# A change to a kernel

A Trainium2 kernel in Tile. Each change is traced through the code before it is run; then its result is given, and at the end why.

## The inputs

From the reference program:

~~~python
D_MODEL = 2048
BATCH = 1
SEQ = 256
DEPTH = 2
ATTN_WIDTH = D_MODEL // 2
DIFF_HEAD_DIM = 64
DIFF_HEADS = ATTN_WIDTH // (2 * DIFF_HEAD_DIM)
S5_WIDTH = D_MODEL // 2
S5_GROUP = 16
S5_GROUPS = S5_WIDTH // S5_GROUP
S5_STATE = 64
IN_WIDTH = 3 * ATTN_WIDTH + S5_WIDTH
MIX_WIDTH = ATTN_WIDTH + S5_WIDTH
Q_BLOCK = 128
RWKV_HEAD = 64
RWKV_HEADS = D_MODEL // RWKV_HEAD
DECAY_LORA = 96
AAA_LORA = 96
GATE_LORA = 256
D_FF = -(-8 * D_MODEL // (3 * 256)) * 256
N_EVEN = (DEPTH + 1) // 2
N_ODD = DEPTH // 2
RMS_EPS = 1e-6
GN_EPS = 64e-5
F32 = jnp.float32
kernel_name = "hybrid_diffattn_s5_rwkv7_sandwich"
~~~

The reference program's inputs, by name, type and shape:

~~~text
x: float32 [1, 256, 2048]
norm_gains: float32 [2, 4, 2048]
ev_w_in: float32 [1, 2048, 4096]
ev_lambda_qk: float32 [1, 4, 64]
ev_attn_subln: float32 [1, 128]
ev_s5_lambda_re: float32 [1, 64, 64]
ev_s5_lambda_im: float32 [1, 64, 64]
ev_s5_log_dt: float32 [1, 64]
ev_s5_b_re: float32 [1, 64, 64, 16]
ev_s5_b_im: float32 [1, 64, 64, 16]
ev_s5_c_re: float32 [1, 64, 16, 64]
ev_s5_c_im: float32 [1, 64, 16, 64]
ev_s5_d: float32 [1, 64, 16]
ev_s5_w_glu: float32 [1, 1024, 1024]
ev_w_out: float32 [1, 2048, 2048]
od_mu: float32 [1, 6, 2048]
od_w_r: float32 [1, 2048, 2048]
od_w_k: float32 [1, 2048, 2048]
od_w_v: float32 [1, 2048, 2048]
od_w0: float32 [1, 2048]
od_w1: float32 [1, 2048, 96]
od_w2: float32 [1, 96, 2048]
od_a0: float32 [1, 2048]
od_a1: float32 [1, 2048, 96]
od_a2: float32 [1, 96, 2048]
od_g1: float32 [1, 2048, 256]
od_g2: float32 [1, 256, 2048]
od_k_k: float32 [1, 2048]
od_k_a: float32 [1, 2048]
od_r_k: float32 [1, 32, 64]
od_ln_w: float32 [1, 2048]
od_ln_b: float32 [1, 2048]
od_w_o: float32 [1, 2048, 2048]
ffn_w_gate: float32 [2, 2048, 5632]
ffn_w_up: float32 [2, 2048, 5632]
ffn_w_down: float32 [2, 5632, 2048]
~~~

## The kernel

This version passes the check below. Parts that the changes do not touch are left out, as marked.

~~~python
import math
from contextlib import ExitStack, contextmanager
import numpy as np
import concourse.bass as bass
import concourse.tile as tile
from concourse import mybir
F32 = mybir.dt.float32
F32R = mybir.dt.float32r
BF16 = mybir.dt.bfloat16
I32 = mybir.dt.int32
AF = mybir.ActivationFunctionType
ALU = mybir.AluOpType
PSUM = bass.MemoryType.PSUM
DRAM = bass.MemoryType.DRAM
P = 128
T = 256
DM = 2048
KD = DM // P
DFF = 5632
KF = DFF // P
CB = 8
NBLK = 6208
GP = 4
NG = 16 // GP
C = 64
NC_ = T // C
LC = 32
HP = 1000
# ... lines 29 to 43 left out
XP = 20000
# ... lines 45 to 47 left out
NW = DM // 512
NF = DFF // 512
LO, LW, LD = 10, 14, 12
TR = 6
PINNED = (mybir.EngineType.Activation, mybir.EngineType.DVE, mybir.EngineType.Pool)
# ... lines 53 to 117 left out
    at, off = {}, 0
    for n, a in parts:
        at[n] = (off, a.shape[1])
# ... lines 121 to 161 left out
def _pack_weights(order, i):
    w = {n: np.asarray(f(i), np.float32) for n, f in WEIGHTS.items()}
    out = np.zeros((NBLK // CB, P, CB, P), np.float32)
    for b, (n, k, m) in enumerate(order):
        s = w[n][k * P:(k + 1) * P, m * P:(m + 1) * P]
        out[b // CB, :s.shape[0], b % CB, :s.shape[1]] = s
    return out.reshape(NBLK // CB, P, CB * P)
class Prog:
    def __init__(self, ctx, tc, d, layouts, dbg=None, stop=99):
        self.tc, self.nc, self.d, self.lay = tc, tc.nc, d, layouts
        self.dbg_fn, self.stop = dbg, stop
        self.n = 0
        self.strict, self.xw = False, []
# ... lines 175 to 181 stand in the diff
        self.sp = E(tc.tile_pool(name="sp", bufs=2))
        self.psg = E(tc.tile_pool(name="psg", bufs=3, space=PSUM))
        self.psa = E(tc.tile_pool(name="psa", bufs=2, space=PSUM))
        self.psb = E(tc.tile_pool(name="psb", bufs=3, space=PSUM))
        self.dp = E(tc.tile_pool(name="dp", bufs=1, space=DRAM))
        self.order = []
        self.wcur = None
        with self.tc.high_priority(offset=50000):
# ... lines 190 to 212 left out
    def slot(self, tag, bufs, dt=F32, shape=None, pool=None):
        return (pool or self.pp).tile(shape or [P, 8, T], dt, tag=tag, name=self.nm(tag), bufs=bufs)
    def arr(self, tag, bufs, n, dt=F32, pool=None):
# ... lines 216 to 228 left out
    def tmp(self, tag, shape=None, dt=F32):
        shape = shape or [P, T]
        n = math.prod(shape[1:])
        tag = self.alias.get(tag, tag)
        bufs, kb = self.TMP[tag]
        assert n <= kb * 256, (tag, shape)
        return (self.sp if tag in ("n", "ts") else self.pp).tile(shape, dt, tag=tag, name=self.nm(tag), bufs=bufs)
    def pg(self):
        return self.psg.tile([P, 512], F32, tag="pg", name=self.nm("pg"))
    def pa(self):
        return self.psa.tile([P, 512], F32, tag="pa", name=self.nm("pa"))
    def pb(self):
        return self.psb.tile([P, 512], F32, tag="pb", name=self.nm("pb"))
    def mm(self, out, lhsT, rhs, start=True, stop=True):
        self.pe(self.nc.tensor.matmul(out, lhsT, rhs, start=start, stop=stop))
    def warm(self, n):
        if n:
            w, ps = self.ident.bitcast(BF16), self.pa()
            for _ in range(n):
                self.pe(self.nc.tensor.matmul(ps[:, :T], w[:, :P], w, start=True, stop=True))
    def pe(self, ins):
# ... lines 250 to 277 stand in the diff
                return [self.slot(*t, F32R, [P, CB * P]) for _ in range(2)]
# ... lines 279 to 285 stand in the diff
            nc.sync.dma_start(r, self.d["wst"][c])
            if raw:
                return (r,)
            if home is not None:
                h, l = self.home(home)
# ... lines 291 to 298 stand in the diff
        self.order.append((w, k, m))
        nc = self.nc
        if b % CB == 0:
            c = b // CB
            self.wcur = self.ahead.pop(c, None) or self.chunk_load(c, raw, pool=pool, home=home)
        assert len(self.wcur) == (1 if raw else 2)
        s = slice((b % CB) * P, (b % CB) * P + P)
        return tuple(t[:, s] for t in self.wcur)
    def blocks(self, w, k, m, n=4, pool=False, home=None):
        o = len(self.order) % CB * P
        assert o + n * P <= CB * P
        for i in range(n):
            self.block(w, k, m + i, pool=pool, home=home)
        return tuple(t[:, o:o + n * P] for t in self.wcur)
    def mmb(self, ps, w, k, m, zh, zl, start, stop):
        o = ps[:, :T]
        if zl is None:
# ... lines 316 to 321 left out
    def n_outer(self, w, m, zH, zL=None, ks=None, ps=None, mid=None):
        self.lab(w + str(m // 4))
        ps = self.pg() if ps is None else ps
        ks = list(ks if ks is not None else range(len(zH)))
# ... lines 326 to 330 left out
    def tile(self, w, m, zH, zL, ks=None):
        self.lab(w + str(m // 4))
        ps = self.pg()
        ks = list(ks if ks is not None else range(len(zH)))
# ... lines 335 to 339 left out
    def k_steps(self, wm, zH, zL=None, tags="gggaabbb"):
        pss = [getattr(self, "p" + tags[a])() for a in range(len(wm))]
# ... lines 342 to 347 left out
    def k_outer(self, wm, zH, zL=None):
        for pss in self.k_steps(wm, zH, zL):
            pass
        return pss
    def hi(self):
        return self.tc.high_priority(offset=HP)
    def split(self, h, l, src, scale=None, lag=False):
        nc = self.nc
        if scale is None:
            nc.scalar.copy(h, src)
        else:
            nc.scalar.activation(h, src, AF.Copy, scale=scale)
        def rest():
            if scale is None:
                nc.vector.tensor_tensor(l, src, h.bitcast(F32), op=ALU.subtract)
            else:
                nc.vector.scalar_tensor_tensor(l, src, scale, h.bitcast(F32), op0=ALU.mult, op1=ALU.subtract)
        if lag:
            return rest
        rest()
    def rms_bc(self, acc, eps=1e-6, half=False, col=None, warm=(0, 0, 0)):
        nc = self.nc
        ps = self.pb()
# ... lines 371 to 384 left out
        for f in sorted({1.0, half}, reverse=True) if half else []:
            R = self.tmp("n")
# ... lines 387 to 397 left out
    def rms(self, ss, eps=1e-6):
        v = self.nc.vector
        s, ms, r = (self.tmp("ts", [P, 1]) for _ in range(3))
        v.tensor_reduce(s, ss, axis=mybir.AxisListType.X, op=ALU.add)
# ... lines 402 to 404 left out
    def rms_two(self, ss, msx, eps=1e-6):
        v, gp = self.nc.vector, self.nc.gpsimd
        s = self.tmp("ts", [P, 3])
        ms, r0, a, b, r1 = (self.tmp("ts", [P, 1]) for _ in range(5))
        v.tensor_reduce(s, ss, axis=mybir.AxisListType.X, op=ALU.add)
# ... lines 410 to 417 left out
    def gain(self, l, j, k):
        o = (l * 4 + j) * 16 + k
        return self.gains[:, o:o + 1]
# ... lines 421 to 423 left out
        def add(self, src, last=False):
            p, nc = self.p, self.p.nc
            sq = p.tmp("n")
            nc.scalar.activation(sq, src, AF.Square)
            if self.cur and not last:
                nc.gpsimd.tensor_tensor(self.cur[0], self.cur[0], sq, op=ALU.add)
            else:
                self.cur.append(sq)
    def halves(self, slots):
        return [t.rearrange("p a b -> p (a b)") for t in slots]
    def load_x(self, src):
        x = self.halves([self.xslots() for _ in range(2)])
        for t in range(2):
            self.nc.sync.dma_start(x[t], src[t])
        return x
    def gain_row(self, l, j, c, n=512, tag="gr"):
        t = self.tmp(tag, [P, n])
        o = (3 * l + j - 1) * DM + c
        self.nc.sync.dma_start(t, self.d["cr"][:, o:o + n])
        return t
# ... lines 444 to 448 left out
    def wide(self, w, n, zH, zL, ks, pss, nb=4, hook=None, first=True, last=True):
        ks = list(ks)
        o = [ps[:, :nb * P] for ps in pss]
        for a, k in enumerate(ks):
            self.lab(w)
            W = self.blocks(w, k, n, nb)
# ... lines 455 to 459 left out
    def skew(self, w, zH, zL, steps, late, homes=(), post=None):
        held, homes = [], list(homes)
        def piece(t, a, W):
            k, n, o, f, e = steps[a]
            self.lab(w)
            self.wmm(o[t], zH[k], zL[k], W, t, f, e)
            if e and post:
                post(t, n // 4, o[t])
        for a, (k, n, *_) in enumerate(steps):
            keep = a >= len(steps) - late
            home = homes.pop(0) if keep and homes and len(self.order) % CB == 0 else None
            self.lab(w)
            W = self.blocks(w, k, n, home=home)
            piece(0, a, W)
            yield 2
            if keep:
                held.append((a, W))
            else:
                piece(1, a, W)
                yield 2
# ... lines 480 to 493 stand in the diff
    def run(self, steps):
        for _ in steps:
            pass
    class Out:
        def __init__(self, p, m, l, j, n=NW, xs=None):
            self.p, self.m, self.l, self.j, self.xs, self.g = p, m, l, j, xs, {}
            self.ss = [p.sp.tile([P, 3, n], F32, tag=f"ss{t}", name=p.nm("ss"), bufs=1) for t in range(2)]
# ... lines 501 to 507 stand in the diff
                self.g[i] = p.gain_row(self.l, self.j, i * 512)
            g = self.g[i]
            ss, m = self.ss[t][:, :, i:i + 1], self.m[t][:, cs]
            junk = lambda: p.tmp("j", [P, 512])
            xt = None
            if self.xs is not None:
                xt = p.tmp("xt", [P, 512])
                nc.sync.dma_start(xt, self.xs[t][:, cs])
            with p.hi():
                if part is not None:
# ... lines 518 to 527 stand in the diff
    def flip(self, ps, src):
        for i in range(src.shape[1] // P):
            self.pe(self.nc.tensor.transpose(ps[:, i * P:(i + 1) * P], src[:, i * P:(i + 1) * P], self.ident))
    def half(self, tiles, k, n, t):
        return tiles[k // 8][:, k % 8:k % 8 + n, t * P:(t + 1) * P]
    def dram(self, shape):
        n = self.nm("dr")
        return self.dp.tile(shape, F32, tag=n, name=n)
    def evac_scaled(self, out, ps, R):
        with self.hi():
            self.nc.vector.tensor_tensor(out, ps, R, op=ALU.mult)
# ... lines 539 to 572 left out
    def sincos(self, x, n):
# ... lines 574 to 580 left out
        rest = 2 * math.pi - c1
# ... lines 582 to 591 left out
        ps, pc = self.sm(n), self.sm(n)
# ... lines 593 to 598 left out
        v.scalar_tensor_tensor(s, ps, 1.0, q, op0=ALU.add, op1=ALU.mult)
# ... lines 600 to 606 left out
        for _ in range(2):
            s2, c2_, ss = self.sm(n), self.sm(n), self.sm(n)
# ... lines 609 to 633 left out
        return self.tc.high_priority(offset=MID)
    def even(self):
        nc, v, gp = self.nc, self.nc.vector, self.nc.gpsimd
        with self.phase("ev"):
# ... lines 638 to 646 left out
            zH, zL = self.arr("Z", 4, 16, F32R), self.arr("Z", 4, 16, F32R)
# ... lines 648 to 653 left out
            _, R, R8 = self.rms_bc(acc.cur, half=0.125, col=r2)
# ... lines 655 to 668 left out
            def s5():
                S = [S0, self.s5_tables(cf, 1)]
# ... lines 671 to 681 left out
            def att():
                for h in range(8):
                    yield from until(lambda: len(st["qk"]) > h and st["vn"] > h // 4)
                    yield LA0
                    yield from self.attn(ce, lam, h, *st["qk"][h], st["v"][:, :, h % 4 * P:h % 4 * P + P], mH[h], mL[h], st)
                    st["att"] += 1
            def main():
                qk = {}
                for w, h in SEQ:
                    if w == "u":
                        ps = yield from self.tile("in", 24 + h, zH, zL)
                        self.evac_scaled(u[h], ps, R)
                        st["u"] += 1
                    elif w == "q":
                        q, k = self.tmp("q"), self.tmp("q")
                        ps = yield from self.tile("in", h, zH, zL)
                        self.evac_scaled(q, ps, R8)
                        ps = yield from self.tile("in", 8 + h, zH, zL)
                        self.evac_scaled(k, ps, R)
                        st["qk"].append((q, k))
                    else:
                        yield from self.values((zH, zL), 4 + h, None, "in", r2, lambda: until(lambda: st["pv"] >= 4 * h), st)
# ... lines 704 to 715 stand in the diff
                yield from first(12, 2)
                for m in range(8):
                    ps = yield from self.tile("glu", m, yH, yL)
                    with self.hi():
                        t, yg, o = self.tmp("t"), self.tmp("t"), self.tmp("t")
                        gp.tensor_tensor(yg, yH[m].bitcast(F32), yL[m].bitcast(F32), op=ALU.add)
                        nc.scalar.activation(t, ps, AF.Tanh, scale=0.5)
                        v.scalar_tensor_tensor(o, t, 1.0, yg, op0=ALU.add, op1=ALU.mult)
                        self.split(gH[m], gL[m], o, 0.5)
                yield from first(14, 2)
# ... lines 726 to 738 stand in the diff
            n = 0
            for d in main():
                n += d
                for side in sides:
                    while side[0] <= n:
                        side[0] = n + next(side[1], 1e9)
# ... lines 745 to 747 left out
    def s5_setup(self, ce):
# ... lines 749 to 751 left out
        keep = self.slot("k", 1, shape=[P, 7, n])
        lr, phi, mag, sn, cs, fr, fi = (keep[:, i] for i in range(7))
# ... lines 754 to 763 left out
        v.tensor_tensor(nre, mag, cs, op=ALU.mult)
# ... lines 765 to 778 left out
    def s5_tables(self, cf, qt):
        self.lab(f"s5t{qt}")
        nc, v, gp = self.nc, self.nc.vector, self.nc.gpsimd
        mag, sn, cs, fr, fi = cf
        NP = 8
        hs = slice(qt * NP, qt * NP + NP)
        S = self.slot("S", 2)
        flat = S.rearrange("p a b -> p (a b)")
        E = flat[:, 0:512].rearrange("p (j i s) -> p j i s", j=NP, i=2)
        M = flat[:, 512:1024].rearrange("p (j i s) -> p j i s", j=NP, i=2)
# ... lines 789 to 818 left out
        gp.tensor_tensor(g, gE, bc(mag, 2), op=ALU.mult)
        w = [self.tmp("s", [P, NP, LC]) for i in range(4)]
        gp.tensor_tensor(w[0], Ec, bc(fr, LC), op=ALU.mult)
        gp.tensor_tensor(w[1], Es, bc(fi, LC), op=ALU.mult)
        gp.tensor_tensor(w[2], Ec, bc(fi, LC), op=ALU.mult)
        gp.tensor_tensor(w[3], Es, bc(fr, LC), op=ALU.mult)
# ... lines 825 to 833 left out
    def s5_in(self, S, qt, u):
        self.lab(f"s5i{qt}")
        nc, v, gp = self.nc, self.nc.vector, self.nc.gpsimd
        NP, M = 8, S["M"]
        zsl = self.xslots if qt % 2 else self.mslots
        S["z"] = z = [zsl(shape=[P, 4, 2, NP, LC]) for _ in range(2)]
        for jj in range(NP):
# ... lines 841 to 851 left out
            for a in range(2):
                cs = slice(4 * a, 4 * a + 4)
# ... lines 854 to 856 left out
    def s5_scan(self, S, qt):
# ... lines 858 to 860 left out
        for c in range(8):
            zc = z[c // 4][:, c % 4]
            if c:
                last = z[(c - 1) // 4][:, (c - 1) % 4, :, :, LC - 1]
# ... lines 865 to 924 left out
    def attn(self, ce, lam, h, q, k, vt, oH, oL, st):
# ... lines 926 to 932 left out
        pss = [self.pa(), self.pa()]
# ... lines 934 to 938 left out
        for qt in range(2):
            nk = P * (qt + 1)
            sc = self.tmp("t2", [P, 2, T])
            mx, nm, ss, rs, r1 = (self.tmp("ts", [P, 2]) for _ in range(5))
# ... lines 943 to 967 left out
        st["pv"] += 1
        on = self.tmp("t")
        ms, mse, r2 = (self.tmp("ts", [P, 2]) for _ in range(3))
        for s in range(2):
            nc.scalar.activation(on[:, s * P:s * P + P], po[:, s * P:s * P + P], AF.Square, accum_out=ms[:, s:s + 1])
        v.tensor_scalar(mse, ms, 1.0 / 128, 1e-5, op0=ALU.mult, op1=ALU.add)
        nc.gpsimd.tensor_tensor(r2, mse, self.mhalf, op=ALU.pow)
        for s in range(2):
            nc.scalar.activation(on[:, s * P:s * P + P], po[:, s * P:s * P + P], AF.Copy, scale=r2[:, s:s + 1])
        yield LA3
        self.lab(f"att{h}")
        pt2 = self.pb()
        for s in range(2):
            self.pe(nc.tensor.transpose(pt2[:, s * P:s * P + P], on[:, s * P:s * P + P], self.ident))
        self.split(oH, oL, pt2[:, :T], sub8)
    def ffn(self, x, l, macc):
        nc, v, gp = self.nc, self.nc.vector, self.nc.gpsimd
# ... lines 985 to 994 stand in the diff
            sx = [self.sp.tile([P, NW], F32, tag=f"sx{t}", name=self.nm("sx"), bufs=1) for t in range(2)]
# ... lines 996 to 1012 stand in the diff
                    self.lab(gw)
# ... lines 1014 to 1031 stand in the diff
            some(0, 1)
            r0 = turn(1, 0, 4)
            add(1, 4, 4)
            r0()
            some(1, 0)
# ... lines 1037 to 1051 stand in the diff
            r0()
            r0 = turn(1, 12, 4)
            self.fetch(6, base)
            r0()
            self.fetch(7, base)
            for t in range(2):
                for q in range(NW):
                    nc.scalar.activation(self.tmp("j", [P, 512]), x[t][:, q * 512:(q + 1) * 512], AF.Square,
                                         accum_out=sx[t][:, q:q + 1])
            self.unpin()
            self.run(self.wide(gw, 0, zH, zL, range(12, KD), g, first=False))
            self.run(self.wide(uw, 0, zH, zL, range(KD), u))
            R, Rh, msx = [], [], []
            with self.hi():
                for t in range(2):
# ... lines 1067 to 1069 left out
                    R.append(r), Rh.append(h), msx.append(ms)
            xs = [self.dram([P, DM]) for _ in range(2)]
            for t in range(2):
                nc.sync.dma_start(xs[t][:], x[t])
            pH, pL, todo = [], [], []
# ... lines 1075 to 1086 left out
            def flips():
                while todo:
                    s, t, a = todo.pop(0)
                    self.lab("flips")
                    with self.hi():
                        ps = self.pa()
                        self.flip(ps, a)
                        ts = slice(t * P, t * P + P)
                        self.split(s[:, 0:4, ts], s[:, 4:8, ts], ps.rearrange("p (a b) -> p a b", b=P))
            pair(0, g, u)
            for i in range(1, NF):
                g, u = [self.pg(), self.pb()], [self.pg(), self.pb()]
                self.run(self.wide(gw, 4 * i, zH, zL, range(KD), g, hook=flips))
                self.run(self.wide(uw, 4 * i, zH, zL, range(KD), u, hook=flips))
# ... lines 1101 to 1103 left out
            out = Prog.Out(self, self.halves([self.mslots() for _ in range(2)]), l, 3, xs=None if l else xs)
            for n in range(NW - 1):
                o = [self.pg(), self.pb()]
# ... lines 1107 to 1113 stand in the diff
                if l:
                    self.R0.append(out.R(t))
                else:
# ... lines 1117 to 1124 stand in the diff
        w = self.tmp("n")[:, :2 * 6 * KD].rearrange("p (a i k) -> p a i k", a=2, k=KD)
        mu, mu1 = w[:, 0], w[:, 1]
        self.nc.sync.dma_start(mu, self.d["cm"].rearrange("p (i k) -> p i k", k=KD))
# ... lines 1128 to 1132 left out
    def rwkv(self, x, macc):
        nc, v, gp = self.nc, self.nc.vector, self.nc.gpsimd
        m, R0, R1 = macc.m, self.R0, self.R1
        self.rest = macc.rest
        with self.phase("od") as po:
            self.po = po
            with self.phase("odb"):
                xs = [self.dram([P, DM]) for _ in range(2)]
                co = {}
                vv = self.rwkv_keys(co, po, xs, x, m, R0, R1)
            with self.phase("odc"):
                self.alias = {"gr": "ft", "j": "T"}
                macc = self.rwkv_values(co, po, vv)
# ... lines 1146 to 1160 left out
        co.update(w0h=w0h, a0h=a0h, hka=hka, oka=oka, pc=pc)
# ... lines 1162 to 1174 left out
    def rwkv_keys(self, co, po, xs, x, m, R0, R1):
        nc, v, gp = self.nc, self.nc.vector, self.nc.gpsimd
# ... lines 1177 to 1189 left out
        def mix(j, HL, k):
            t = self.tmp("m")
            mix1(j, k, t)
            self.split(HL[0][k], HL[1][k], t)
        def mixes(j, tag="MA"):
# ... lines 1195 to 1198 left out
        mx = lambda: self.arr("MA", 4, 16, F32, po)
        rs = [[self.slot("MB", 4, F32R, pool=po) for _ in range(2)] for _ in range(2)]
        rr = tuple([s[k // 8][:, k % 8] for k in range(KD)] for s in rs)
        def norm(t, q, eng=None):
            cs = slice(q * 512, q * 512 + 512)
            xq, mq = x[t][:, cs], m[t][:, cs]
            with self.hi():
                v.scalar_tensor_tensor(xq, mq, R0[t], xq, op0=ALU.mult, op1=ALU.add)
                if eng:
                    eng.tensor_scalar(mq, xq, R1[t], None, op0=ALU.mult)
                else:
                    nc.scalar.activation(mq, xq, AF.Copy, scale=R1[t])
# ... lines 1211 to 1217 stand in the diff
                w = self.slot("XI", 2, shape=[P, 2, 4, P], pool=po)
                t1, t2 = w[:, 0], w[:, 1]
                if t == 0:
                    gp.memset(t1[:, :, 0:1], 0.0)
                for i in range(4):
                    o, c = (t1[:, i], h[k + i][:, b - 1:b + P - 1]) if t else (t1[:, i, 1:], h[k + i][:, 0:P - 1])
                    nc.scalar.activation(o, c, AF.Copy, scale=mu[:, k + i:k + i + 1])
            return t, k, t1, t2
        def mix4(t, k, t1, t2):
            with self.hi():
# ... lines 1228 to 1230 left out
                return self.split(self.half(rs[0], k, 4, t), self.half(rs[1], k, 4, t), t2, lag=True)
        pss, W, base = [self.pg(), self.pg()], [], len(self.order) // CB
        def some(t, q):
            for k in range(4 * q, min(4 * q + 4, LW)):
                self.lab("wr")
                if t == 0:
# ... lines 1237 to 1248 stand in the diff
        l0()
        l0 = mix4(*w)
# ... lines 1251 to 1265 stand in the diff
        norm(1, 1)
        l0 = mix4(*w)
        self.fetch(6, base)
        some(0, 3)
        w = turn(1, 1)
        l0()
        norm(1, 2)
        l0 = mix4(*w)
        some(1, 0)
        w = turn(1, 2)
        l0()
        norm(1, 3)
        l0 = mix4(*w)
        some(1, 1)
        w = turn(1, 3)
        l0()
        l0 = mix4(*w)
        self.fetch(7, base)
        l0()
        some(1, 2)
        some(1, 3)
        self.unpin()
        r4 = self.dram([P, 4, T])
        def back():
            for t in range(2):
                ps = self.pa()
                self.flip(ps, rt[t])
                d = self.tmp("ak", [P, 4, P])
                with self.hi():
                    nc.scalar.copy(d, ps.rearrange("p (a b) -> p a b", b=P))
                nc.sync.dma_start(r4[:, :, t * P:(t + 1) * P], d)
        self.run(self.wide("wr", 0, *rr, range(LW, KD), pss, first=False))
        rt = [self.tmp("ak", [P, 512]) for _ in range(2)]
        for t in range(2):
            with self.hi():
                nc.scalar.copy(rt[t], pss[t])
        self.strict = False
        for t in range(2):
            nc.sync.dma_start(xs[t][:], x[t])
        Rd = [r4[:, j] for j in range(4)] + [self.dram([P, T])[:] for _ in range(12)]
        def evac_r(j, ps):
            t = self.tmp("KR")
            with self.hi():
# ... lines 1309 to 1361 left out
        nc, v, gp = self.nc, self.nc.vector, self.nc.gpsimd
# ... lines 1363 to 1368 left out
        ps = self.pb()
# ... lines 1370 to 1381 left out
        nc.scalar.activation(iv, ld, AF.Exp, scale=-1.0)
# ... lines 1383 to 1386 left out
        nc.scalar.activation(kf, ta, AF.Identity, scale=col("hka"), bias=col("oka"))
# ... lines 1388 to 1393 left out
        ps = self.pb()
# ... lines 1395 to 1407 left out
        ps = self.n_outer("wk", j, *kk)
# ... lines 1409 to 1413 left out
        nc.scalar.activation(sq, k, AF.Square, scale=col("k_k"))
# ... lines 1415 to 1421 left out
        ps = self.pa()
# ... lines 1423 to 1438 left out
        ps = self.pa().rearrange("p (c h t) -> p c h t", c=NC_, h=2)
# ... lines 1440 to 1452 left out
        ps = self.pb()
# ... lines 1454 to 1476 left out
    def inverse2(self, co, po, hf, Td):
# ... lines 1478 to 1481 left out
        A, W = (self.slot("XI", 2, shape=[P, 2, 16, B], pool=po) for _ in range(2))
# ... lines 1483 to 1489 left out
        ps = self.pb()
# ... lines 1491 to 1497 left out
        ps = self.pb()
# ... lines 1499 to 1506 left out
    def values(self, vv, g, V, w="wv", col=None, wait=None, st=None):
        zH, zL = vv
        pss = [self.pg(), self.pg()]
        for k in range(KD):
            h, l = self.blocks(w, k, GP * g)
            for t in range(2):
                self.lab(f"{w}{g}")
                ts = slice(t * P, t * P + P)
                self.mm(pss[t], zH[k][:, ts], h, k == 0, False)
                self.mm(pss[t], zH[k][:, ts], l, False, False)
                self.mm(pss[t], zL[k][:, ts], h, False, k == KD - 1)
                yield 2
        if wait:
            yield from wait()
            st["v"] = V = self.slot("V", 1, shape=[P, 2, 512])
            st["vn"] += 1
        with self.hi():
            if col is not None:
                for t in range(2):
                    self.nc.scalar.activation(V[:, t], pss[t], AF.Copy, scale=col[:, t:t + 1])
            else:
                self.nc.scalar.copy(V[:, 0], pss[0])
                self.nc.vector.tensor_copy(V[:, 1], pss[1])
    def rwkv_values(self, co, po, vv):
        nc, v, gp = self.nc, self.nc.vector, self.nc.gpsimd
# ... lines 1532 to 1538 left out
        part = self.halves([self.xslots(), self.mslots()])
        V = [Vs[:, g % 2] for g in range(NG)]
# ... lines 1541 to 1560 left out
        late = []
        def end():
# ... lines 1563 to 1566 left out
        for s in range(NG * NC_):
# ... lines 1568 to 1576 left out
            while c == NC_ - 1 and g + 1 < NG and g + 1 not in have:
                fill(1)
            nxt = self.chunk(co, g, c, cur, nxt, fill, i2)
            if late and late[0][0] <= s - LAG:
                end()
            if c % 2:
                with self.mid():
                    late.append((s, self.finish(co, g, c // 2, Y, V[g], cur) + (oT[g],)))
            cur = nxt
        fill(FE)
        while late:
            end()
        fill(1000)
        out = Prog.Out(self, [self.halves([self.mslots()])[0], part[1]], 1, 1)
        self.run(self.wo(oT, NG - 1, part, out))
        self.strict = False
        return out
# ... lines 1594 to 1600 stand in the diff
                out.add(pss, n, part)
                continue
            with self.hi():
                for t in range(2):
                    if g == 0:
                        self.nc.scalar.copy(part[t][:, cs], pss[t])
                    else:
# ... lines 1608 to 1619 stand in the diff
        hf, NH, x0 = g // 2, 2 * GP, (g % 2) * 2 * GP
        hr = [slice(0, 64), slice(64, 128)]
        ix = lambda a: a.rearrange("p (x c) t -> p x c t", c=NC_)
        Tt = self.tmp("T", [C, NH, C])
        nc.sync.dma_start(Tt, ix(co["Tf"][hf])[:, x0:x0 + NH, c])
        CH = self.tmp("CH", [P, 2, GP, 2, C])
        nc.sync.dma_start(CH, co["CH"][g][:, c])
# ... lines 1627 to 1631 left out
        for h in range(2):
            nc.sync.dma_start(QB[hr[h], :, h], co["CH"][g][hr[h], c, 0, :, 1])
            nc.sync.dma_start(MV[hr[h], :, 0], ak[:, :, h])
            nc.scalar.copy(VB[hr[h], :, h], vs[:, :, h])
        ps = self.pa()
        for p in range(GP):
            self.mm(ps[:, p * P:(p + 1) * P], CH[:, 1, p].rearrange("p b t -> p (b t)"), QB[:, p].rearrange("p h t -> p (h t)"))
        MU = self.tmp("MU", [C, GP, 2, C])
        pv = ps.rearrange("p (j h t) -> p j h t", h=2, t=C)
# ... lines 1641 to 1662 left out
    def chunk(self, co, g, c, I, nxt, fill, i2):
# ... lines 1664 to 1666 left out
        S, CH, MU, uv, tk = co["S"], I["CH"], I["MU"], I["uv"], I["tk"]
        hd = lambda a: a.rearrange("p (x i) -> p x i", i=C)
        xs = [slice(x * C, x * C + C) for x in range(NH)]
        with self.mid():
# ... lines 1671 to 1678 left out
            gs = self.tmp("gs", [P, 512])
# ... lines 1680 to 1719 left out
        nc, v, gp = self.nc, self.nc.vector, self.nc.gpsimd
# ... lines 1721 to 1741 left out
    def finish2(self, co, g, t, Y, G, o):
        self.lab(f"fin{g}")
        nc, v = self.nc, self.nc.vector
        ps = self.pa()
# ... lines 1746 to 1748 left out
        ts = slice(t * P, t * P + P)
        zz = z.rearrange("p (j t) -> p j t", t=P)
        v.tensor_tensor(zz, ps.rearrange("p (j t) -> p j t", t=P), G, op=ALU.mult)
        self.split(o[:, 0:GP, ts], o[:, GP:2 * GP, ts], zz)
    def forward(self, out):
        macc = self.even()
        x = self.load_x([self.d["cx"][:, t * DM:(t + 1) * DM] for t in range(2)])
        x, macc = self.ffn(x, 0, macc)
        x, macc = self.rwkv(x, macc)
# ... lines 1758 to 1775 stand in the diff
    from concourse.bass_utils import run_bass_kernel_spmd
    inputs = {k: np.asarray(v) for k, v in inputs.items()}
    lays = {k: _layout(f, inputs) for k, f in CONST_SETS.items()}
# ... lines 1779 to 1784 left out
    d = {k: nc.dram_tensor(k, a.shape, F32, kind="ExternalInput").ap() for k, a in arrays.items()}
    d["wst"] = nc.dram_tensor("wst", (NBLK // CB, P, CB * P), F32, kind="ExternalInput").ap()
    out = nc.dram_tensor("out", (P, KD, T), F32, kind="ExternalOutput").ap()
    with tile.TileContext(nc, schedule_with_timeline_sim=True) as tc, ExitStack() as ctx:
        p = Prog(ctx, tc, d, {k: (l, a.shape[1]) for k, (a, l) in lays.items()})
        p.forward(out)
    assert len(p.order) == NBLK
    arrays["wst"] = _pack_weights(p.order, inputs)
# ... lines 1793 to 1795 left out
~~~

## The check

Each version is built for the chip and then run in the instruction-level simulator with its race detector on. The run must end, and the outputs must be finite and agree with the reference within bounds. A version can fail by a data race, a semaphore race, a deadlock, NaN or inf, wrong values, a read of memory that it has not written, or a refusal by the build. The simulator fills memory that was never written with NaN and refuses most reads of bytes that still belong to an earlier tile. Tile gives a tile its slot at its first write; tiles of one tag take their slots in the order in which the code first writes them, while other ready work may be reordered; a deadlock over slots is found when the kernel is built. The race detector takes semaphore waits and drains, with what follows from them, as order. Queue order serves between TensorE's matmuls and transposes, except in the row-tile case below; on another engine it does not order a compute instruction's write after an earlier compute instruction's read, whatever the distance. It also counts as data races, when nothing orders them, two engines on one PSUM bank and 32-partition quadrant, reads included; two matmuls from different row tiles of one tiling mode into one bank and quadrant; and two Pool instructions in which different Q7 cores both read or both write the same 16 partitions, the cores being counted from each operand's start partition. A wait on an engine's compute instruction covers its earlier compute instructions. Most reads of SBUF or PSUM bytes last written under another tensor's name are refused, padding included.

## Change 1, to the kernel above

~~~diff
--- before.py
+++ after.py
@@ -175,7 +175,7 @@
         self.ahead = {}
         self.alias = {}
         self.R0, self.R1 = [], []
-        self.mark, self.loose, self.gate = None, set(), {}
+        self.mark, self.gate = None, {}
         E = ctx.enter_context
         self.cp = E(tc.tile_pool(name="cp", bufs=1))
         self.wp = E(tc.tile_pool(name="wp", bufs=3))
@@ -250,28 +250,33 @@
         if self.strict:
             self.tc.keep_in_program_order(ins)
     def pin(self):
-        self.mark, self.loose, self.gate = self.nc.cur_bb.bb.instructions[-1], set(), {}
+        self.mark, self.late, self.spots, self.gate = self.nc.cur_bb.bb.instructions[-1], [], {}, {}
+    def due(self, n=0):
+        while len(self.late) > n:
+            self.spots.setdefault(self.nc.cur_bb.bb.instructions[-1].name, []).extend(self.late.pop(0))
     def unpin(self):
         traced = self.nc.cur_bb.bb.instructions
         start = next(k for k in reversed(range(len(traced))) if traced[k] is self.mark) + 1
+        moved = {i.name for a in self.spots.values() for i in a}
         last = {}
-        for i in traced[start:]:
-            if i.engine in PINNED and i.name not in self.loose:
-                if i.engine in last:
-                    self.after(i, last[i.engine])
-                last[i.engine] = i
+        for a in traced[start:]:
+            for i in ([] if a.name in moved else [a]) + self.spots.get(a.name, []):
+                if i.engine in PINNED:
+                    if i.engine in last:
+                        self.after(i, last[i.engine])
+                    last[i.engine] = i
+        assert not self.late
         self.mark, self.gate = None, last
     def after(self, i, j):
         self.tc.add_manual_dep(i, j.name, mybir.DependencyInfo(mybir.DependencyClass.NoSync, mybir.DependencyReason.DATA),
                                reason="order")
-    def gated(self, ins, loose=False):
+    def gated(self, ins):
         i = ins.ins
-        if loose:
-            self.loose.add(i.name)
-        elif self.mark is None and i.engine in self.gate:
+        if self.mark is None and i.engine in self.gate:
             self.after(i, self.gate[i.engine])
-    def fetch(self, i, base, home=None, loose=False):
-        self.ahead[base + i] = self.chunk_load(base + i, home=home, hp=XP if loose else HP, loose=loose)
+    def fetch(self, i, base, home=None):
+        assert len(self.order) <= (base + i) * CB
+        self.ahead[base + i] = self.chunk_load(base + i, home=home)
     def home(self, t):
         if isinstance(t, tuple):
             if t[0] == "CH":
@@ -279,7 +284,7 @@
             t = self.slot(*t, F32R, pool=t[0] == "MA" and self.po or None)
         t = t.rearrange("p a b -> p (a b)")
         return [t[:, :CB * P], t[:, CB * P:]]
-    def chunk_load(self, c, raw=False, hp=None, pool=False, home=None, loose=False):
+    def chunk_load(self, c, raw=False, hp=None, pool=False, home=None):
         nc = self.nc
         with self.tc.high_priority(offset=HP if hp is None else hp):
             r = self.wp.tile([P, CB * P], F32, tag="wr", name=f"wr{c}")
@@ -291,8 +296,8 @@
             else:
                 h = self.wp.tile([P, CB * P], F32R, tag="wh", name=f"wh{c}")
                 l = self.wp.tile([P, CB * P], F32R, tag="wl", name=f"wl{c}")
-            self.gated(nc.scalar.copy(h, r), loose)
-            self.gated((nc.gpsimd if pool else nc.vector).tensor_tensor(l, r, h.bitcast(F32), op=ALU.subtract), loose)
+            self.gated(nc.scalar.copy(h, r))
+            self.gated((nc.gpsimd if pool else nc.vector).tensor_tensor(l, r, h.bitcast(F32), op=ALU.subtract))
             return (h, l)
     def block(self, w, k, m, raw=False, pool=False, home=None):
         b = len(self.order)
@@ -480,14 +485,15 @@
         for a, W in held:
             piece(1, a, W)
             yield 2
-    def seam(self, out, R, part=None):
+    def seam(self, out, R, part=None, x=None):
         def post(t, i, ps):
             if i == NW - 1 and t == 0:
                 self.pin()
-            n = len(self.nc.cur_bb.bb.instructions)
-            out.half(t, i, ps, part, i == NW - 1)
-            if t:
-                self.loose.update(a.name for a in self.nc.cur_bb.bb.instructions[n:])
+            end = self.nc.cur_bb.bb.instructions[-1]
+            out.seam(t, i, ps, part and part(t, i), x)
+            if t and i == NW - 1:
+                traced = self.nc.cur_bb.bb.instructions
+                self.late.append(traced[next(k for k in reversed(range(len(traced))) if traced[k] is end) + 1:])
             elif i == NW - 1:
                 R(0)
         return post
@@ -501,7 +507,7 @@
         def add(self, pss, i, part=None):
             for t in range(2):
                 self.half(t, i, pss[t], part)
-        def half(self, t, i, ps, part=None, last=False):
+        def half(self, t, i, ps, part=None):
             p, nc, cs = self.p, self.p.nc, slice(i * 512, i * 512 + 512)
             v, gp = nc.vector, nc.gpsimd
             if i not in self.g:
@@ -518,10 +524,32 @@
                     v.tensor_tensor(m, ps, part[t][:, cs], op=ALU.add)
                     ps = m
                 nc.scalar.activation(junk(), ps, AF.Square, accum_out=ss[:, 0])
-                (gp if part is not None and not last else v).tensor_tensor(m, ps, g, op=ALU.mult)
+                (gp if part is not None else v).tensor_tensor(m, ps, g, op=ALU.mult)
                 if xt is not None:
                     v.scalar_tensor_tensor(xt, xt, 2.0, m, op0=ALU.mult, op1=ALU.mult, accum_out=ss[:, 1])
                     nc.scalar.activation(junk(), m, AF.Square, accum_out=ss[:, 2])
+        def ready(self, i):
+            with self.p.tc.high_priority(offset=HP):
+                self.g[i] = [self.p.gain_row(self.l, self.j, i * 512 + o, 256, "n") for o in (0, 256)]
+        def seam(self, t, i, ps, part=None, x=None):
+            p, nc, v, c = self.p, self.p.nc, self.p.nc.vector, i * 512
+            ss, m = self.ss[t][:, :, i:i + 1], self.m[t]
+            junk = lambda: p.pb()
+            with p.hi():
+                if part is not None:
+                    for o, a in part:
+                        v.tensor_tensor(m[:, c + o:c + o + a.shape[1]], ps[:, o:o + a.shape[1]], a, op=ALU.add)
+                    ps = m[:, c:c + 512]
+                if part is not None:
+                    nc.scalar.activation(junk(), ps, AF.Square, accum_out=ss[:, 0])
+                for o in (0, 256):
+                    v.tensor_tensor(m[:, c + o:c + o + 256], ps[:, o:o + 256], self.g[i][o // 256], op=ALU.mult)
+                if part is None:
+                    nc.scalar.activation(junk(), ps, AF.Square, accum_out=ss[:, 0])
+                if x is not None:
+                    v.scalar_tensor_tensor(junk(), x[t][:, c:c + 512], 2.0, m[:, c:c + 512], op0=ALU.mult, op1=ALU.mult,
+                                           accum_out=ss[:, 1])
+                    nc.scalar.activation(junk(), m[:, c:c + 512], AF.Square, accum_out=ss[:, 2])
         def R(self, t, msx=None):
             with self.p.hi():
                 return self.p.rms(self.ss[t][:, 0])[0] if msx is None else self.p.rms_two(self.ss[t], msx[t])
@@ -704,12 +732,17 @@
                 gH, gL = self.arr("Z", 4, 8, F32R), self.arr("Z", 4, 8, F32R)
                 part = self.halves([self.slot("Z", 4) for _ in range(2)])
                 yield from until(lambda: st["att"] >= OH)
+                tail = []
                 def first(n, nb=4):
                     pss = [self.pg(), self.pg()]
                     yield from self.wide("out", n, mH, mL, range(0, OH), pss, nb)
                     with self.hi():
                         for t in range(2):
-                            nc.scalar.copy(part[t][:, n * P:(n + nb) * P], pss[t][:, :nb * P])
+                            to = part[t][:, n * P:(n + nb) * P]
+                            if t and n >= 12:
+                                to = self.tmp("n")
+                                tail.append(to)
+                            nc.scalar.copy(to, pss[t][:, :nb * P])
                 for n in range(0, 12, 4):
                     yield from first(n)
                 yield from until(lambda: st["s5"] == 4)
@@ -726,13 +759,15 @@
                 yield from until(lambda: st["att"] == 8)
                 out = Prog.Out(self, self.halves([self.mslots() for _ in range(2)]), 0, 1)
                 ks = range(OH, 16)
+                out.ready(NW - 1)
                 for n in range(NW - 1):
                     pss = [self.pg(), self.pg()]
                     yield from self.wide("out", 4 * n, mH + gH, mL + gL, ks, pss)
                     out.add(pss, n, part)
+                rest = lambda t, i: [(0, tail[0]), (256, tail[1])] if t else [(0, part[0][:, 512 * i:512 * i + 512])]
                 pss = [self.pg(), self.pg()]
                 yield from self.skew("out", mH + gH, mL + gL, [(k, 4 * NW - 4, pss, k == OH, k == 15) for k in ks], LO,
-                                     [("S", 2), ("S", 2)], self.seam(out, lambda t: self.R0.append(out.R(t)), part))
+                                     [("S", 2), ("S", 2)], self.seam(out, lambda t: self.R0.append(out.R(t)), rest))
                 st["out"] = out
             sides = [[0, att()], [L0, s5()]]
             self.strict = STRICT
@@ -985,10 +1020,8 @@
         out, m, R0 = macc, macc.m, self.R0
         gw, uw, dw = f"gate{l}", f"up{l}", f"down{l}"
         with self.phase(f"ffn{l}"):
-            pa, gs = self.slot("PA", 4, F32R), []
-            for q in range(4):
-                with self.tc.high_priority(offset=XP):
-                    gs.append(self.gain_row(l, 2, q * 512, tag="e"))
+            pa = self.slot("PA", 4, F32R)
+            zs = [self.tmp("e", [P, 512])]
             sH, sL = ([self.slot("Z", 4, F32R) for _ in range(2)] for _ in range(2))
             zH, zL = ([s[k // 8][:, k % 8] for k in range(KD)] for s in (sH, sL))
             pb = self.slot("PB", 3, F32R)
@@ -996,17 +1029,18 @@
             self.strict = True
             def add(t, k, n):
                 cs = slice(k * P, (k + n) * P)
-                xp, xg = x[t][:, cs], m[t][:, cs]
                 with self.hi():
-                    v.scalar_tensor_tensor(xp, xg, R0[t], xp, op0=ALU.mult, op1=ALU.add)
-                    v.tensor_tensor(xg, xp, gs[k // 4][:, k % 4 * P:(k % 4 + n) * P], op=ALU.mult)
+                    v.scalar_tensor_tensor(x[t][:, cs], m[t][:, cs], R0[t], x[t][:, cs], op0=ALU.mult, op1=ALU.add)
             def turn(t, k, n):
                 self.lab("stage")
                 with self.hi():
-                    ps = self.pa()
-                    self.flip(ps, m[t][:, k * P:(k + n) * P])
-                    pv = ps[:, :n * P].rearrange("p (a b) -> p a b", b=P)
-                    return self.split(self.half(sH, k, n, t), self.half(sL, k, n, t), pv, lag=True)
+                    ps, z = self.pa(), zs.pop(0) if zs else self.tmp("e", [P, 512])
+                    self.flip(ps, x[t][:, k * P:(k + n) * P])
+                    for i in range(n):
+                        nc.scalar.activation(z[:, i * P:(i + 1) * P], ps[:, i * P:(i + 1) * P], AF.Copy,
+                                             scale=self.gain(l, 2, k + i))
+                    zv = z[:, :n * P].rearrange("p (a b) -> p a b", b=P)
+                    return self.split(self.half(sH, k, n, t), self.half(sL, k, n, t), zv, lag=True)
             g, u, W, base = [self.pg(), self.pb()], [self.pg(), self.pb()], [], len(self.order) // CB
             def some(t, q):
                 for k in range(4 * q, 4 * q + 4):
@@ -1014,18 +1048,21 @@
                     if t == 0:
                         W.append(self.blocks(gw, k, 0))
                     self.wmm(g[t], zH[k], zL[k], W[k], t, k == 0, False)
-            for i in range(2):
-                self.fetch(i, base, ("PC", 2), loose=True)
+            self.fetch(0, base, ("PC", 2))
             add(0, 0, 1)
             add(0, 1, 3)
             r0, r1 = turn(0, 0, 1), turn(0, 1, 3)
+            self.due(2)
             r0()
+            self.fetch(1, base, ("PC", 2))
             add(0, 4, 4)
             r1()
-            self.fetch(2, base)
+            self.due(1)
             some(0, 0)
             r0 = turn(0, 4, 4)
+            self.fetch(2, base)
             r0()
+            self.due()
             R0.append(out.R(1))
             self.fetch(3, base)
             add(1, 0, 4)
@@ -1037,15 +1074,15 @@
             r0 = turn(1, 4, 4)
             add(0, 8, 4)
             r0()
-            self.fetch(4, base)
+            self.fetch(4, base, pa)
             some(1, 1)
             r0 = turn(0, 8, 4)
             add(1, 8, 4)
             r0()
             r0 = turn(1, 8, 4)
+            self.fetch(5, base, pb)
             add(0, 12, 4)
             r0()
-            self.fetch(5, base)
             self.run(self.wide(gw, 0, zH, zL, range(8, 12), g, first=False, last=False))
             r0 = turn(0, 12, 4)
             add(1, 12, 4)
@@ -1107,7 +1144,9 @@
                 self.run(self.wide(dw, 4 * n, pH, pL, range(KF), o, hook=flips))
                 out.add(o, n)
             o = [self.pg(), self.pb()]
-            ks = [*range(20), *range(36, KF), *range(32, 36), *range(20, 32)]
+            ks = [*range(36, KF), *range(20), *range(32, 36), *range(20, 32)]
+            out.ready(NW - 1)
+            x = self.load_x([a[:] for a in xs])
             steps = [(k, 4 * NW - 4, o, k == ks[0], k == ks[-1]) for k in ks]
             self.R0, self.R1 = [], []
             def rest(t):
@@ -1117,8 +1156,7 @@
                     for a, b in zip((self.R0, self.R1), out.R(t, msx)):
                         a.append(b)
             out.rest = rest
-            self.run(self.skew(dw, pH, pL, steps, LD, [("Z", 4)] * (3 if l else 4), self.seam(out, rest)))
-            x = self.load_x([a[:] for a in xs])
+            self.run(self.skew(dw, pH, pL, steps, LD, [("Z", 4)] * (3 if l else 4), self.seam(out, rest, x=None if l else x)))
             return x, out
     def mix_consts(self):
         v = self.nc.vector
@@ -1211,7 +1249,7 @@
         def turn(t, q):
             self.lab("mix")
             with self.hi():
-                ps = self.pb()
+                ps = self.pa()
                 self.flip(ps, m[t][:, q * 512:q * 512 + 512])
                 k, b = 4 * q, t * P
                 nc.scalar.copy(self.half(hs, k, 4, t), ps.rearrange("p (a b) -> p a b", b=P))
@@ -1237,12 +1275,11 @@
                     W.append(self.blocks("wr", k, 0))
                 self.wmm(pss[t], rr[0][k], rr[1][k], W[k], t, k == 0, False)
         self.strict = True
-        for i in range(4):
-            self.fetch(i, base, ("MA", 4), loose=True)
-        self.fetch(4, base, loose=True)
+        self.fetch(0, base, ("MA", 4))
         norm(0, 0, v)
         w = turn(0, 0)
         norm(0, 1)
+        self.fetch(1, base, ("MA", 4))
         l0 = mix4(*w)
         w = turn(0, 1)
         norm(0, 2)
@@ -1251,15 +1288,19 @@
         some(0, 0)
         w = turn(0, 2)
         l0()
+        self.fetch(2, base, ("MA", 4))
         l0 = mix4(*w)
+        self.due()
+        self.fetch(3, base, ("MA", 4))
         norm(0, 3)
         some(0, 1)
         w = turn(0, 3)
         l0()
         self.rest(1)
         l0 = mix4(*w)
+        self.fetch(4, base)
+        norm(1, 0, v)
         self.fetch(5, base)
-        norm(1, 0, v)
         some(0, 2)
         w = turn(1, 0)
         l0()
@@ -1594,7 +1635,7 @@
     def wo(self, oT, g, part, out=None):
         zH, zL = ({g * GP + p: oT[g][:, a + p] for p in range(GP)} for a in (0, GP))
         ks = range(g * GP, g * GP + GP)
-        for n in range(NW - 3 if out else NW):
+        for n in range(NW - 2 if out else NW):
             pss, cs = [self.pg(), self.pg()], slice(n * 512, n * 512 + 512)
             yield from self.wide("wo", 4 * n, zH, zL, ks, pss)
             if out:
@@ -1608,12 +1649,14 @@
                         self.nc.vector.tensor_tensor(part[t][:, cs], pss[t], part[t][:, cs], op=ALU.add)
         if out:
             steps = []
-            for n in range(NW - 3, NW):
+            for n in range(NW - 2, NW):
+                out.ready(n)
                 pss = [self.pg(), self.pb()]
                 steps += [(k, 4 * n, pss, k == ks[0], k == ks[-1]) for k in ks]
             self.R0 = []
-            yield from self.skew("wo", zH, zL, steps, len(steps), [("CH", 2), ("MA", 4), ("MA", 4)],
-                                 self.seam(out, lambda t: self.R0.append(out.R(t)), part))
+            yield from self.skew("wo", zH, zL, steps, len(steps), [("CH", 2)],
+                                 self.seam(out, lambda t: self.R0.append(out.R(t)),
+                                           lambda t, i: [(0, part[t][:, 512 * i:512 * i + 512])]))
     def chunk_in(self, co, g, c, Vs):
         self.lab(f"pre{g}")
         nc, v = self.nc, self.nc.vector
@@ -1758,18 +1801,23 @@
         x, macc = self.ffn(x, 1, macc)
         m, R = macc.m, self.R0
         nc, v = self.nc, self.nc.vector
-        def last(t, q):
+        def add(t, q):
             cs = slice(q * 512, q * 512 + 512)
             v.scalar_tensor_tensor(x[t][:, cs], m[t][:, cs], R[t], x[t][:, cs], op0=ALU.mult, op1=ALU.add)
-            ps = self.pa()
+        def turn(t, q):
+            cs, ps = slice(q * 512, q * 512 + 512), self.pa()
             self.flip(ps, x[t][:, cs])
             (nc.scalar.copy if q % 2 else v.tensor_copy)(m[t][:, cs], ps)
             nc.sync.dma_start(out[:, 4 * q:4 * q + 4, t * P:(t + 1) * P], m[t][:, cs].rearrange("p (a b) -> p a b", b=P))
-        for q in range(NW):
-            last(0, q)
-        macc.rest(1)
-        for q in range(NW):
-            last(1, q)
+        for t in range(2):
+            add(t, 0)
+            for q in range(NW):
+                if q < NW - 1:
+                    add(t, q + 1)
+                turn(t, q)
+            if t == 0:
+                self.due()
+                macc.rest(1)
         self.unpin()
 def kernel(**inputs):
     import concourse.bacc as bacc
~~~

### Trace

1. The hunks, in order.
   - Pin machinery: `loose` goes; `late`, `spots`, `due`, `moved` come in.
   - `fetch`/`chunk_load`: no `loose`; new `assert len(self.order) <= (base + i) * CB`.
   - `seam`/`Out.seam`/`ready`: gain rows as two 256-wide "n" tiles, junk outputs into `pb()` PSUM banks.
   - Even: the last t=1 partials go to `tail` "n" tiles.
   - ffn: flips `x`, not `m`; gain applied after the transpose through "e" tiles; fetches 4 and 5 land in `pa`, `pb`.
   - ffn tail: new `ks` order, `load_x` moved before `skew`.
   - rwkv: `turn` takes `pa()`; fetches respaced. wo: two late column groups, one home. forward: split add/turn, `due`.

2. Pin chain. Only one list is appended per pin, at `t and i == NW - 1`. So `due(2)` and `due(1)` find length 1 and do nothing; `due()` files it under the last traced name, `assert not self.late` holds. In ffn that `due()` stands before `out.R(1)`; in rwkv before `self.rest(1)`; in forward before `macc.rest(1)`. A forward anchor is an SP DMA, not in PINNED, but the inner loop still adds the spots. The first pin precedes each `due`, so `self.late` exists.

3. Can an instruction traced ahead of `due()` need something the moved group does? The group reads `ps`, `m[1]`, partials, gains and in l=0 `x[1]`. Before `due()`, ffn does `add(0,…)` and `turn(0,…)`; rwkv does norms of t=0 only; forward does t=0 only. No data edge runs backward. Slots are the other route. The group first-writes `pb` junk tiles. ffn's `g[1]` and `u[1]` are `pb` tiles, but `some(0, 0)` writes `g[0]`, a `pg`; `g[1]` waits for `some(1, 0)`, after `due()`. rwkv's `turn` moved from `pb` to `pa`, so no later pb tile is first written before the group. That closes the cycle.

4. PSUM counts. Pools are 3+2+3 = 8 banks. wo holds pg, pb for n=2 and pg, pb for n=3: pg 2 of 3, pb 2 of 3, one pb left for junk. With every step late, all t=0 pieces precede the t=1 ones, so early junk even runs with pb empty. ffn's last `o` holds one pb. Junk is fp32 [P,512], one bank; ScalarE and VectorE may write 4-byte PSUM by the Trainium skill's PSUM page, and the DVE `scalar_tensor_tensor` has both tensor inputs in SBUF. Nothing reads junk. Closed.

5. Numbers in `Out.seam`. Even t=0: part is one piece (0, 512 wide). t=1: `tail[0]` at 0 and `tail[1]` at 256, each 256 wide, written by `first(12, 2)` and `first(14, 2)` with `n >= 12`. The columns 1536..2047 of `part[1]` lose their writer; does anyone read them? `out.add` runs n=0..2, columns 0..1535, and the seam reads tail. No reader. The square sum precedes the gain in both branches: with part it reads `m` before the in-place multiply, without part it reads `ps`. Same values as `half`.

6. "n" tiles. Even needs `tail` 2 + gains 2 = 4 live together; wo needs gains for n=2 and n=3, also 4, since t=1 follows all of t=0. `TMP["n"]` is in lines left out. Both new uses peak at the same four, and R, R8 are last read before `first`. Fewer than four bufs would deadlock at build; nothing printed says so. mix_consts takes one more while the two ffn gains live: three.

7. Fetch assert. `blocks` already demands alignment, and chunks are loaded at b % 8 == 0. ffn: order is base*8 at fetches 0 and 1; `some(0,0)` takes 4×4 = 16 blocks, then fetch 2 needs ≤ base*8+16, equal. After `some(0,1)`, 32 blocks: fetch 4 equal, fetch 5 passes; wide over 8..11 takes 16, then 6 and 7. rwkv: 0 and 1 before `some(0,0)`, 2 and 3 before `some(0,1)`, 4 and 5 before `some(0,2)`, 6 before `some(0,3)`, all met.

8. Weight slots. wo: 8 steps are 4 chunks, 1 in CH and 3 in `wh`/`wl` of bufs 3: fits. ffn: chunks 2, 3, 6 in wp, 4 and 5 in `pa`, `pb` ([P,8,256] = 2048, halves of 1024 = CB*P). Chunk 7 waits for chunk 2, freed by `some(1,1)`, earlier on PE. rwkv: 4, 5, 6 in wp, 7 waits on `some(1,2)`, whose operands k 8..11 come before `fetch(7)` in the chain. The slots of `pa` and `pb` are later reused under the same tags; Tile holds the new tile's write until after the wide reads.

9. ffn transpose. Old: x times row gain j=2, then flip. New: flip x, then `scale=self.gain(l, 2, k + i)`, a [P,1] column on the transposed partitions: the same product. z is written for n*128 columns and read for the same; the lagged subtract reads z and h. "e" has two live at `r0, r1`; even one buffer would drain, since `r0` waits on no later ACT work. `zs` is consumed first, so first writes keep order.

10. `load_x` ahead of `skew`. The new x tiles may await slots that hold products. `ks` now begins 36..43, done for both halves at once; index 32 onward is still 20..31, the held ones, as before. A DMA traced early is only held until its slot's readers are placed; neither `strict` (PE) nor PINNED covers SP, so weight loads proceed. Even if x waited for the t=1 pieces, those are PE work whose weights were split before the pin, so DVE waiting on x forms no ring. The seam of t=0 reads `x` after the loads under that name. For l=1 the seam gets None and only `ss[:, 0]` is read by `R`; for l=0 all three planes are written.

11. Phase memory. Homes PC and MA are now written in chain before `due()`. The moved group's reads in even are m, tail and gains (sp), with `part[1]` no longer needed, so Z frees without it. wo reads part[1], which is m[1] itself and outlives the phase. No ring.

12. forward: `add(t, q+1)` precedes `turn(t, q)`; q=3 is added at q=2. Each turn flips x and overwrites m of the same columns, already consumed.

13. Weighing: the riskiest access is the moved t=1 group with its `pb` junk, closed by `ps = self.pa()` in rwkv and the `due()` before `some(1, 0)`. What remains is the hidden buffer count of "n", a build deadlock if below four. The forecast is a pass.

Verdict before the run: it passes the check (chance of passing: 73 in 100).

### Result

The version passed the check.

## Why change 1 passed

A near version deadlocked:

~~~text
DeadlockException: Deadlock detected!
Tile n2048_22141 (needed by I-22142, InstDMACopy from kernel.py::446) is waiting for a slot of tag 'n' of pool 'sp' (bufs=5); all of that tag's slots are held by n1837_17131, n1838_17133, n1841_17137, n1842_17139, n995_8667.
Tile wh373_10569 (needed by I-10571, InstTensorCopy from kernel.py::298) is waiting for a slot of tag 'wh' of pool 'wp' (bufs=3); all of that tag's slots are held by wh371_10482, wh372_10531, wh373_10545.
Tile wr376_10728 (needed by I-10729, InstDMACopy from kernel.py::290) is waiting for a slot of tag 'wr' of pool 'wp' (bufs=3); all of that tag's slots are held by wr373_10567, wr374_10580, wr375_10671.
[cut]
~~~

From that version to this one (the hunks that bear on the fault; 8 others are left out):

~~~diff
--- before.py
+++ after.py
@@ -276,4 +276,5 @@
             self.after(i, self.gate[i.engine])
     def fetch(self, i, base, home=None):
+        assert len(self.order) <= (base + i) * CB
         self.ahead[base + i] = self.chunk_load(base + i, home=home)
     def home(self, t):
@@ -1290,17 +1292,17 @@
         l0 = mix4(*w)
         self.due()
+        self.fetch(3, base, ("MA", 4))
         norm(0, 3)
         some(0, 1)
         w = turn(0, 3)
         l0()
-        self.fetch(3, base, ("MA", 4))
         self.rest(1)
         l0 = mix4(*w)
         self.fetch(4, base)
         norm(1, 0, v)
+        self.fetch(5, base)
         some(0, 2)
         w = turn(1, 0)
         l0()
-        self.fetch(5, base)
         norm(1, 1)
         l0 = mix4(*w)
~~~

The tightest place is rwkv's weight prefetch. `base` is 368: chunks 368 to 371 belong in MA, leaving 372, 373 and 374 for the three `wh` slots. That holds only if each `fetch` precedes the `some` that uses its chunk. Now `fetch(3, base, ("MA", 4))` stands before `some(0, 1)` and `fetch(5, base)` before `some(0, 2)`. The new assert checks this: 16 blocks taken against a bound of 24, and 32 against 40, both counted from `base * CB`.

The near version had 32 against 24 and 48 against 40. `ahead.pop(c, None)` found nothing, so `block` loaded 371 into `wp` and later 373 too; each late `fetch` loaded its chunk again. The message shows both effects: `wh371_10482` holds a `wh` slot, and `wh373_10569` waits beside `wh373_10545`.

The likely ring, as the printed part of the message lists no PE instruction: `wh371` is freed by `some(1, 1)`. On PE, kept in program order, that follows `some(0, 3)`, which needs `wh374`. By the tag's first-write order `wh374` stands behind the second `wh373`. This ring needs no pinned chain. The waiting `n2048` is likely a consequence. The rule comes from the code and Tile's slot order.

On a chip. No chip run of this version is shown, and a pass in the simulator leaves that open.

The trace in hindsight. The forecast was right. Steps 7 and 8 decided it: every fetch bound recounts correctly, and "4, 5, 6 in wp" is the three-slot fit the near version broke. The final weighing named the `pb` junk group instead.

Step 11 is false: "Homes PC and MA are now written in chain before `due()`". `fetch(3, base, ("MA", 4))` follows rwkv's `self.due()`; only three of the four MA fetches precede it.

Step 5 is false in one clause: "The square sum precedes the gain in both branches". Without `part` the two gain multiplies are written first and the `Square` after them; its sum is still the ungained one because it reads `ps`, which the multiplies into `m` leave unchanged.

Step 6 rested on left-out lines for the count of "n" and on a guess for the place of `mix_consts`; the message gives bufs=5, so the feared count below four does not occur. The pass settles that neither the "n" tiles nor the moved group with its `pb` junk deadlocks in this build.

To carry over. When prefetches are respaced around their consumers, compare the consumer's position with each prefetched chunk at every call: a late prefetch makes the consumer load the chunk into the shared pool and then loads it again, which can close a slot ring with in-order PE work.
